# Two-layer trunk of retention, windowed attention, token mixing and gated FFN

A Trainium2 kernel in raw Bass, and a series of changes to it. Each change is traced through the code, then its result is given.

Each of two layers runs nine input panels, then token mixing, retention, attention, an output projection and a gated FFN, over 512 tokens plus 256 context tokens, which layer 1 takes only as keys and values. Weights and activations are split into a high part, made on Activation, and a low part, made on Pool or Vector, so that the tensor engine can form products in three passes. In the attention loop a unit is one query block and one key head: the tensor engine scores, Vector masks and scales, Activation exponentiates, and `s_at` and `stats` alternate by unit parity while the group norm of the retention result is interleaved. SBUF tensors of different phases share addresses through `overlay`, and the eight PSUM banks are reused by hand. Only explicit semaphore counts order the engines.

## The inputs

The reference program's inputs, by name, type and shape:

~~~text
x: float32 [1, 512, 1024]
c: float32 [1, 1024]
ctx: float32 [1, 256, 1024]
c_ctx: float32 [1024]
w_mod: float32 [2, 1024, 6144]
b_mod: float32 [2, 6144]
norm1_g: float32 [2, 1024]
norm2_g: float32 [2, 1024]
w_in: float32 [2, 1024, 2304]
ret_decay_f: float32 [2, 4]
ret_decay_b: float32 [2, 4]
ret_norm_g: float32 [2, 256]
attn_sink: float32 [2, 8]
cm_norm_g: float32 [2, 256]
cm_w_s: float32 [2, 4, 128, 128]
cm_b_s: float32 [2, 4, 128]
w_out: float32 [2, 1024, 1024]
w_gate: float32 [2, 1024, 2816]
w_up: float32 [2, 1024, 2816]
w_down: float32 [2, 2816, 1024]
final_norm_g: float32 [1024]
~~~

## The kernel

This version passes the check below. Parts that the changes do not touch are left out, as marked.

~~~python
from contextlib import ExitStack
import concourse.bass as bass
from concourse import mybir
F32 = mybir.dt.float32
F32R = mybir.dt.float32r
ALU = mybir.AluOpType
ACT = mybir.ActivationFunctionType
AX_X = mybir.AxisListType.X
P = 128
D = 1024
KC = D // P
DEPTH = 2
SX = 512
SC = 256
NT = SX + SC
HD = 64
EPS = 1e-6
SCALE = HD ** -0.5
FFN = 2816
FSTEPS = FFN // 256
IN_W = 2304
MASKED = -1e30
C_RQ, C_RK, C_RV, C_RG, C_AQ, C_AK, C_CU, C_CV = 0, 256, 512, 768, 1024, 1536, 1792, 2048
PANELS = ["rv", "rk", "akav", "rq", "cv", "cu", "aq0", "aq1", "rg"]
PANEL_COL = {"rv": C_RV, "rk": C_RK, "akav": C_AK, "rq": C_RQ, "cv": C_CV, "cu": C_CU, "rg": C_RG}
NP_IN = len(PANELS)
NP_CTX = 3
V_AT, CV_AT = 3, 6
R_N1, R_N2, R_NF, R_RN, R_CN, N_ROWS = 0, 16, 32, 40, 44, 48
N_BROWS = DEPTH * 48
K_EYE, K_ONES, K_BLK, K_SEL, K_MASK, K_MASK3, K_DIST, K_RC, K_RS = 0, 128, 256, 384, 386, 1026, 1538, 2434, 2946
K_ALL = 3458
DIST_W = 896
class Chain:
    def __init__(self, eng, sem):
        self.eng, self.sem, self.n, self.shift = eng, sem, 0, 0
    def then(self, ins):
        ins.then_inc(self.sem, 1)
        self.n += 1
        return ins
    def wait(self):
        self.eng.wait_ge(self.sem, self.n + self.shift)
    def link(self, ins):
        self.then(ins)
        self.wait()
        return ins
def trunk(nc, x, c, ctx_in, c_ctx, w_mod, b_mod, norm1_g, norm2_g, w_in, ret_decay_f, ret_decay_b, ret_norm_g,
          attn_sink, cm_norm_g, cm_w_s, cm_b_s, w_out, w_gate, w_up, w_down, final_norm_g, consts, out):
    stack = ExitStack()
    with stack:
        def sb(name, shape, dt=F32):
            return stack.enter_context(nc.sbuf_tensor(name, shape, dt))
        sems = {}
        def sem(name):
            if name not in sems:
                sems[name] = stack.enter_context(nc.semaphore(name))
            return sems[name]
        def overlay(specs, under=()):
            with ExitStack() as phase:
                for name, shape, dt in list(under) + list(specs):
                    t = phase.enter_context(nc.sbuf_tensor(name, shape, dt))
                    made[name] = t
            return [made[s[0]] for s in specs if not s[0].startswith("n")]
        made = {}
        K = sb("consts_sb", [P, K_ALL])
# ... lines 66 to 103 left out
        Z_DVE = (0, 4)
        Z_POOL = tuple(k for k in range(KC) if k not in Z_DVE)
        attn_base = [("aq", [P, 4, NT], F32), ("ak", [P, NT], F32), ("vtok", [P, 6, 384], F32)]
        attn_base += [("rg", [P, 2, NT], F32)]
        mix_base = attn_base + [("rq", [P, 2, NT], F32), ("rk", [P, 2, NT], F32), ("cu", [P, 2, NT], F32)]
        mixers = mix_base + [("cvt", [P, 6, 256], F32), ("vT", [P, 3, NT], F32), ("rtmp", [P, 2, SX], F32),
                             ("shuf", [P, SX], F32), ("cmst", [P, 2, 24], F32)]
        aq, ak, vtok, rg, rq, rk, cu, cvt, vT, rtmp, shuf, cmst = overlay(mixers)
        cmf = rtmp
        cmsq = vT[:, 0:2, :].rearrange("p a (t n) -> p (a t) n", n=256)
        T, TC, TD, Pm, osb = overlay([
            ("T", [P, 2, DIST_W], F32), ("TC", [P, 2, 640], F32), ("TD", [P, 640], F32), ("Pm", [P, 3, SX], F32),
            ("osb", [P, 2, NT], F32)],
            under=[(n + "_r", s, d) for n, s, d in mix_base])
        gn = Pm[:, :, :].rearrange("p a n -> p (a n)").rearrange("p (a n) -> p a n", a=2)
        oc, gsq = gn[:, 0, :], gn[:, 1, :]
        aqh, aql = zh[:, 2:6, :], zl[:, 2:6, :]
        akh, akl = (t[1][:, :, :].rearrange("p h n -> p (h n)")[:, 0:2 * NT].rearrange("p (g n) -> p g n", g=2)
                    for t in (wh, wl))
        s_at, pT = overlay([("s_at", [P, 2, 4, 640], F32), ("pT", [P, 5, SX], F32)],
                           under=[(n + "_a", s, d) for n, s, d in attn_base])
        hh, hl, gs, hf, raw_d, raw_m, wh_d, wl_d, wh_m, wl_m = overlay([
# ... lines 126 to 131 left out
        ps = stack.enter_context(nc.psum_tensor("ps", [P, 8, 512], F32))
        def parts(l_or_w):
            return [(0, SX, 0)] + ([(SX, NT, 1)] if l_or_w else [])
# ... lines 135 to 140 left out
        A_IN = [0, NP_IN + 4 + FSTEPS]
        A_OUT = [a + NP_IN for a in A_IN]
        A_GATE = [a + 4 for a in A_OUT]
        N_MODB = 2 * NP_IN
        B_UP = [N_MODB, N_MODB + FSTEPS]
        J_IN, J_FFN = 4, 4 + NP_IN
        def z_wait(eng, u, k):
            if k in Z_DVE:
                eng.wait_ge(sem("z_dve"), len(Z_DVE) * u + Z_DVE.index(k) + 1)
            else:
                eng.wait_ge(sem("z_pool"), len(Z_POOL) * u + Z_POOL.index(k) + 1)
        block = stack.enter_context(nc.Block())
        @block.sync
        def _(sp):
            def startup_panel(q):
                dst = [raw[0], raw[1], raw_s][q % 3]
                J, half = q // 2, q % 2
                sp.dma_start(dst[:, :].rearrange("p (j n) -> p j n", j=4),
                             mod_v[0][:, 4 * half:4 * half + 4, 512 * J:512 * J + 512]).then_inc(sem(f"st_ld{q % 3}"), 16)
# ... lines 160 to 167 left out
            for v, n in ((norm1_g.rearrange("l (k p) -> (l k) p", p=P), 16), (norm2_g.rearrange("l (k p) -> (l k) p", p=P), 16),
                         (final_norm_g.rearrange("(k p) -> k p", p=P), 8), (ret_norm_g.rearrange("l (k p) -> (l k) p", p=P), 4),
                         (cm_norm_g.rearrange("l (k p) -> (l k) p", p=P), 4)):
                sp.dma_start(rows_a[rows:rows + n, :], v).then_inc(sem("ld_small"), 16)
                rows += n
            sp.dma_start(rows_b[:, :], b_mod.rearrange("l (k p) -> (l k) p", p=P)).then_inc(sem("ld_small"), 16)
# ... lines 174 to 185 left out
            def a_free(a, first=False):
                sp.wait_ge(sem("st_hi" if first else "hiA"), 7 if first else 2 * a)
                sp.wait_ge(sem("st_lo" if first else "loA"), 7 if first else 2 * a)
# ... lines 189 to 214 left out
            def load_out(l, p):
                a_free(A_OUT[l] + p)
                dst = raw[0][:, :].rearrange("p (k n) -> p k n", k=KC)
                cols = slice(256 * p, 256 * p + 256)
                sp.dma_start(dst[:, 0:2, :], wout_v[l][:, 0:2, cols]).then_inc(sem(f"ld_out{l}"), 16)
                for part in range(2):
                    rows = w_out[l, 256 + 256 * part:512 + 256 * part, cols].rearrange("(k p) n -> p k n", p=HD)
                    sp.dma_start(dst[64 * part:64 * part + 64, 2:6, :], rows).then_inc(sem(f"ld_out{l}"), 16)
                sp.dma_start(dst[:, 6:8, :], wout_v[l][:, 6:8, cols]).then_inc(sem(f"ld_out{l}"), 16)
            def load_ffn(l, s):
                a_free(A_GATE[l] + s)
# ... lines 226 to 253 left out
            for l in range(DEPTH):
# ... lines 255 to 259 left out
                load_ffn(l, 0)
                sp.wait_ge(sem("use_a"), 2 * A_GATE[l])
                load_down(l, 0, first=True)
                if l == 0:
# ... lines 264 to 270 left out
                    load_down(l, s)
            for g in range(8):
                half, t = g // 4, g % 4
                sp.wait_ge(sem("fin_evac"), g + 1)
                sp.dma_start(out[0, P * t:P * t + P, 512 * half:512 * half + 512],
                             otok[:, t, 512 * half:512 * half + 512]).then_inc(sem("stored"), 16)
            sp.wait_ge(sem("stored"), 16 * 8)
        @block.gpsimd
        def _(pool):
            ch = Chain(pool, sem("pool_chain"))
            def lo(dst, src, hi, done):
                nc.gpsimd.tensor_tensor(dst, src, hi.bitcast(F32), ALU.subtract).then_inc(sem(done), 1)
            def raw_half(buf, h):
                return buf[:, :].rearrange("p (k j n) -> p j k n", k=KC, j=2)[:, h]
            def slot_half(t, h):
                return t[:, h, :].rearrange("p (k n) -> p k n", k=KC)
            def lo_a(a, h):
                pool.wait_ge(sem("hiA"), 2 * a + h + 1)
                lo(slot_half(wl[0], h), raw_half(raw[0], h), slot_half(wh[0], h), "loA")
            def lo_b(b, h):
                pool.wait_ge(sem("hiB"), 2 * b + h + 1)
                lo(slot_half(wl[1], h), raw_half(raw[1], h), slot_half(wh[1], h), "loB")
            def lo_modm(m, h):
                pool.wait_ge(sem("hiM"), m + 1)
                lo(wl_m[:, h, :], raw_m[:, 1024 * h:1024 * h + 1024], wh_m[:, h, :], "loM")
            def lo_down(l, s):
                for h in range(2):
                    pool.wait_ge(sem(f"hiD{l}"), 2 * s + h + 1)
                    lo(wl_d[:, h, :], raw_d[:, 1024 * h:1024 * h + 1024], wh_d[:, h, :], f"loD{l}")
            def norm(u, W):
                nxz = (norm_later if u else norm_start)[3]
                for k in Z_POOL:
                    pool.wait_ge(sem("nzf_rdy"), 8 * u + k + 1)
                    pool.wait_ge(sem("zh_rdy"), 8 * u + k + 1)
                    lo(zl[:, k, 0:W], nxz[:, k % 3, 0:W], zh[:, k, 0:W], "z_pool")
            lo_a(0, 0)
            lo_a(0, 1)
            norm(0, NT)
            with pool.Fori(1, NP_IN + 1) as a:
                lo_a(a, 0)
                lo_a(a, 1)
            for l in range(DEPTH):
                if l:
                    norm(2, NT)
                    with pool.Fori(A_IN[l] + 1, A_OUT[l] + 1) as a:
                        lo_a(a, 0)
                        lo_a(a, 1)
                pool.wait_ge(sem("loA"), 2 * A_OUT[l] + 2)
                for kv in range(2):
                    pool.wait_ge(sem(f"qk_hi{l}"), kv + 1)
                    rows, rest = slice(HD * kv, HD * kv + HD), slice(HD - HD * kv, P - HD * kv)
                    zeros = blk[rest, HD * kv:HD * kv + HD].unsqueeze(1).to_broadcast([HD, NT // HD, HD])
                    for t in (akh, akl):
                        ch.link(nc.gpsimd.tensor_tensor(t[rest, kv, :].rearrange("p (a n) -> p a n", n=HD), zeros, zeros,
                                                        ALU.subtract))
                    lo(akl[rows, kv, :], ak[rows, :], akh[rows, kv, :], f"qk_lo{l}")
                    pool.wait_ge(sem(f"qk_lo{l}"), kv + 1)
                for q in range(4):
                    W = NT if l == 0 else SX
                    pool.wait_ge(sem(f"qk_hi{l}"), 3 + q)
                    lo(aql[:, q, 0:W], aq[:, q, 0:W], aqh[:, q, 0:W], f"qk_lo{l}")
                with pool.Fori(A_OUT[l] + 1, A_GATE[l] + 1) as a:
                    lo_a(a, 0)
                    lo_a(a, 1)
                lo_b(B_UP[l], 0)
                lo_b(B_UP[l], 1)
# ... lines 337 to 357 left out
        def _(act):
            ch = Chain(act, sem("act_chain"))
            def copy(dst, src):
                return nc.scalar.activation(dst, src, ACT.Copy)
            def raw_half(buf, h):
                return buf[:, :].rearrange("p (k j n) -> p j k n", k=KC, j=2)[:, h]
            def slot_half(t, h):
                return t[:, h, :].rearrange("p (k n) -> p k n", k=KC)
            def hi_a(a, h, loaded, value, first=False):
# ... lines 367 to 369 left out
                else:
                    act.wait_ge(sem("use_a"), 2 * a + h - 1)
                copy(slot_half(wh[0], h), raw_half(raw[0], h)).then_inc(sem("hiA"), 1)
            def hi_modb(b, h, first=False):
                act.wait_ge(sem("ld_modb"), 16 * (b + 1))
                if first:
                    act.wait_ge(sem("st_use"), 8)
                else:
                    act.wait_ge(sem("use_b"), 2 * b + h - 1)
                copy(wh[1][:, h, :], raw[1][:, 1024 * h:1024 * h + 1024]).then_inc(sem("hiB"), 1)
            def hi_b(l, s, h):
                act.wait_ge(sem(f"ld_up{l}"), 16 * (s + 1))
                act.wait_ge(sem("use_b"), 2 * (B_UP[l] + s) + h - 1)
                copy(slot_half(wh[1], h), raw_half(raw[1], h)).then_inc(sem("hiB"), 1)
            def hi_modm(m, h, first=False, panel=None):
                act.wait_ge(sem("ld_modm"), 16 * (panel + 1))
                if not first:
                    act.wait_ge(sem("use_m"), m - 1)
                copy(wh_m[:, h, :], raw_m[:, 1024 * h:1024 * h + 1024]).then_inc(sem("hiM"), 1)
            def hi_down(l, s, first=False):
                act.wait_ge(sem(f"ld_down{l}"), 16 * (s + 1))
# ... lines 391 to 394 left out
                for h in range(2):
                    copy(wh_d[:, h, :], raw_d[:, 1024 * h:1024 * h + 1024]).then_inc(sem(f"hiD{l}"), 1)
            def square(u, k, W):
                nsq = (norm_later if u else norm_start)[0]
                if k >= 2:
                    act.wait_ge(sem("nacc_rdy"), 8 * u + k - 1)
                nc.scalar.activation(nsq[:, k % 2, 0:W], xT[:, k, 0:W], ACT.Square).then_inc(sem("nsq_rdy"), 1)
            def norm_root(u, W):
                nrb = (norm_later if u else norm_start)[2]
                act.wait_ge(sem("nvar_rdy"), u + 1)
                nc.scalar.activation(nrb[:, 0:W], nrb[:, 0:W], ACT.Sqrt).then_inc(sem("nrms_rdy"), 1)
# ... lines 406 to 439 left out
            for l in range(DEPTH):
                W = NT if l == 0 else SX
# ... lines 442 to 454 left out
                for p, name in enumerate(PANELS):
                    for h in range(2):
                        n = 2 * p + h
                        act.wait_ge(sem("use_a"), 2 * (a0 + p) + h + 1)
                        if p + 1 < NP_IN:
                            hi_a(a0 + p + 1, h, f"ld_in{l}", ld[p + 2])
# ... lines 461 to 465 left out
                        if is_rope:
# ... lines 467 to 469 left out
                            if rope_n >= 2:
                                act.wait_ge(sem(f"rope_done{l}"), rope_n - 1)
                            copy(rtmp[:, rope_n % 2, :], px).then_inc(sem(f"ev_in{l}"), 1)
                            rope_n += 1
                        else:
# ... lines 475 to 478 left out
                            if ctx:
                                nc.scalar.activation(dst[:, SX:NT], pc, func)
                            nc.scalar.activation(dst[:, 0:SX], px, func).then_inc(sem(f"ev_in{l}"), 1)
                        if l == 0 and h == 0:
                            hi_modb(2 * p + 1, 0)
# ... lines 484 to 491 left out
                    if p == V_AT:
                        for v in range(3):
                            act.wait_ge(sem(f"vtr_mm{l}"), v + 1)
                            cols = slice(P * v, P * v + P)
                            copy(vtok[:, 4:6, cols], ps[:, 7, 0:SC].rearrange("p (t n) -> p t n", t=2))
                            copy(vtok[:, 0:4, cols], ps[:, 5 + v % 2, :].rearrange("p (t n) -> p t n", t=4)).then_inc(sem(f"vtr_ev{l}"), 1)
                    if p == CV_AT:
                        for v in range(2):
                            act.wait_ge(sem(f"vtr_mm{l}"), 4 + v)
                            cols = slice(P * v, P * v + P)
                            if l == 0:
                                copy(cvt[:, 4:6, cols], ps[:, 7, 0:SC].rearrange("p (t n) -> p t n", t=2))
                            copy(cvt[:, 0:4, cols], ps[:, 5 + v % 2, :].rearrange("p (t n) -> p t n", t=4)).then_inc(sem(f"vtr_ev{l}"), 1)
                def tables(h):
                    act.wait_ge(sem(f"T_arg{l}"), h + 1)
                    i, b = l * 4 + h, h % 2
                    nc.scalar.activation(T[:, b, :], T[:, b, :], ACT.Exp)
                    nc.scalar.activation(TC[:, b, :], dist[:, 0:640], ACT.Exp, bias=blg[:, i:i + 1], scale=lg[:, i:i + 1])
                    if h:
                        act.wait_ge(sem(f"T_done{l}"), h)
                    nc.scalar.activation(TD[:, :], dist[:, 0:640], ACT.Exp, bias=blg[:, 8 + i:9 + i],
                                         scale=nlg[:, 8 + i:9 + i]).then_inc(sem(f"T_exp{l}"), 1)
                tables(0)
                e = 0
                for c0, c1, s in parts(l == 0):
                    for r in range(2):
                        act.wait_ge(sem(f"cm_f{l}"), e + 1)
                        copy(zh[:, 6 + r, c0:c1], cmf[:, e % 2, 0:c1 - c0]).then_inc(sem(f"cm_hi{l}"), 1)
                        e += 1
                for h in range(4):
                    if h:
                        tables(h)
                    else:
                        act.wait_ge(sem("use_a"), 2 * A_OUT[l])
                        act.wait_ge(sem("use_b"), 2 * B_UP[l])
                        act.wait_ge(sem(f"rope_done{l}"), 9)
                        for kv in range(2):
                            rows = slice(HD * kv, HD * kv + HD)
                            copy(akh[rows, kv, :], ak[rows, :]).then_inc(sem(f"qk_hi{l}"), 1)
                        for q in range(4):
                            copy(aqh[:, q, 0:W], aq[:, q, 0:W]).then_inc(sem(f"qk_hi{l}"), 1)
                    if h % 2:
                        r = h // 2
                        act.wait_ge(sem(f"ret_pv{l}"), (r + 1) * (16 if l == 0 else 12))
                        if l == 0:
                            copy(osb[:, r, SX:NT], ps[:, 6, 0:SC])
                        copy(osb[:, r, 0:SX], ps[:, 5, :]).then_inc(sem(f"osb_rdy{l}"), 1)
                gn_jobs = [(r, c0, c1) for r in range(2) for c0, c1, s in parts(l == 0)]
                def gn_square(j):
                    if j < len(gn_jobs):
                        n = gn_jobs[j][2] - gn_jobs[j][1]
                        act.wait_ge(sem(f"oc_rdy{l}"), j + 1)
                        nc.scalar.activation(gsq[:, 0:n], oc[:, 0:n], ACT.Square).then_inc(sem(f"gsq_rdy{l}"), 1)
                def gn_root(j):
                    if j < len(gn_jobs):
                        r, c0, c1 = gn_jobs[j]
                        act.wait_ge(sem(f"gvar_rdy{l}"), j + 1)
                        nc.scalar.activation(gsq[:, 0:c1 - c0], gsq[:, 0:c1 - c0], ACT.Sqrt).then_inc(sem(f"gstd_rdy{l}"), 1)
                        act.wait_ge(sem(f"ret_f{l}"), j + 1)
                        copy(zh[:, r, c0:c1], oc[:, 0:c1 - c0]).then_inc(sem(f"ret_hi{l}"), 1)
                blocks = list(range(4)) + ([4, 5] if l == 0 else [])
                units = [(i, kv) for i in blocks for kv in range(2)]
                g = 0
                def softmax(u):
                    i, kv = units[u]
                    wd = len(local(i)) * P + SC
                    act.wait_ge(sem(f"at_nb{l}"), u + 1)
                    nc.scalar.activation(stats[:, u % 2, 12:16], stats[:, u % 2, 8:12], ACT.Exp)
                    for c in range(4):
                        last = nc.scalar.activation(s_at[:, u % 2, c, 0:wd], s_at[:, u % 2, c, 0:wd], ACT.Exp,
                                                    bias=stats[:, u % 2, 4 + c:5 + c],
                                                    accum_out=stats[:, u % 2, 16 + c:17 + c])
                    last.then_inc(sem(f"at_exp{l}"), 1)
                def local(i):
                    return list(range(max(i - 1, 0), min(i + 1, 3) + 1)) if i < 4 else []
                def after(u):
                    nonlocal g
                    i, kv = units[u]
                    for kk in range(len(local(i)) + 2):
                        act.wait_ge(sem(f"at_tr{l}"), g + 1)
                        if kk == 0 and u:
                            act.wait_ge(sem(f"at_o{l}"), u)
                        copy(pT[:, kk, :], ps[:, 5 + g % 2, :]).then_inc(sem(f"at_pt{l}"), 1)
                        g += 1
                    if kv == 1:
                        act.wait_ge(sem(f"at_o{l}"), u + 1)
                        copy(zh[:, 2:6, P * i:P * i + P], ps[:, 7, :].rearrange("p (c q) -> p c q", c=4)).then_inc(sem(f"at_hi{l}"), 1)
                for u in range(len(units)):
                    softmax(u)
                    gn_square(u)
                    if u:
                        after(u - 1)
                    gn_root(u)
                after(len(units) - 1)
                for p in range(4):
                    for h in range(2):
                        a = A_OUT[l] + p + 1
                        if p < 3:
                            hi_a(a, h, f"ld_out{l}", 64 * (p + 2))
                        else:
                            hi_a(a, h, f"ld_gate{l}", 16)
                        if p or h:
# ... lines 594 to 604 left out
                def chunk(s, h, par):
                    n = 2 * s + h
                    act.wait_ge(sem("use_b"), 2 * (B_UP[l] + s) + h + 1)
                    act.wait_ge(sem(f"ev_h{l}"), n + 1)
                    nc.scalar.activation(gs[:, 0:SX], ps[:, 3 * h, :], ACT.Silu).then_inc(sem(f"gs_rdy{l}"), 1)
                    if l == 0:
                        nc.scalar.activation(gs[:, SX:NT], ps[:, 3 * h + 2, 0:SC], ACT.Silu).then_inc(sem(f"gs_rdy{l}"), 1)
                    return n
                def chunk_hi(s, h, par):
                    n = 2 * s + h
                    act.wait_ge(sem(f"ev_h{l}"), n + 2)
                    copy(hh[:, par, h, 0:W], hf[:, 0:W]).then_inc(sem(f"hh_rdy{l}"), 1)
                def ffn_step(s, par, first=False, last=False, first_down=False):
                    if not first:
# ... lines 619 to 638 left out
                W = NT if l == 0 else SX
# ... lines 640 to 645 left out
            for half in range(2):
                for t in range(4):
                    g = 4 * half + t
                    act.wait_ge(sem("fin_mm"), g + 1)
                    copy(otok[:, t, 512 * half:512 * half + 512], ps[:, 2 + g % 2, :]).then_inc(sem("fin_evac"), 1)
        @block.vector
        def _(dve):
            ch = Chain(dve, sem("dve_chain"))
            V = nc.vector
            def mod_copy(*done):
                dve.wait_ge(sem(done[0]), done[1])
                V.tensor_copy(modrow[:, :], ps[0:4, MODBANK[0], :]).then_inc(sem("modrow_rdy"), 1)
            MODBANK, MODCOLS = [4], [7]
# ... lines 659 to 681 left out
            def norm_parts(W):
                return [(0, SX, 0)] + ([(SX, NT, 1)] if W == NT else [])
# ... lines 684 to 689 left out
            def norm_recip(u, W):
                nrb = (norm_later if u else norm_start)[2]
                dve.wait_ge(sem("nrms_rdy"), u + 1)
                ch.link(V.reciprocal(nrb[:, 0:W], nrb[:, 0:W]))
            def start_scaled(k):
                ch.then(V.tensor_tensor(xr_start[:, k, :], xT[:, k, :], norm_start[2][:, :], ALU.mult))
            def log_decay_a():
                dve.wait_ge(sem("ld_small"), 16 * 18)
                ch.link(V.tensor_scalar(lt3[:, :], dec[:, :], -1.0, None, ALU.mult))
                V.tensor_tensor(lt1[:, :], dec[:, :], lt3[:, :], ALU.max).then_inc(sem("lg_ax"), 1)
# ... lines 700 to 765 left out
                def lo(k):
                    if k in Z_DVE:
                        dve.wait_ge(sem("nzf_rdy"), 8 * u + k + 1)
                        dve.wait_ge(sem("zh_rdy"), 8 * u + k + 1)
                        V.tensor_tensor(zl[:, k, 0:W], nxz[:, k % 3, 0:W], zh[:, k, 0:W].bitcast(F32), ALU.subtract
                                        ).then_inc(sem("z_dve"), 1)
# ... lines 772 to 788 left out
            for l in range(DEPTH):
                W = NT if l == 0 else SX
# ... lines 791 to 797 left out
                G = 4 * nt
                cv = cvt[:, 0:nt, :].rearrange("p t (g d) -> p (t g) d", d=HD)
                sq = cmsq[:, 0:nt, :].rearrange("p t (g d) -> p (t g) d", d=HD)
                def wide(i):
                    return cmst[:, i, 0:G].unsqueeze(2).to_broadcast([P, G, HD])
# ... lines 803 to 890 left out
                def gn_centre(j):
                    if j < len(gn_jobs):
                        r, c0, c1 = gn_jobs[j]
                        dve.wait_ge(sem(f"gmean_mm{l}"), j + 1)
                        V.tensor_tensor(oc[:, 0:c1 - c0], osb[:, r, c0:c1], ps[:, 4, 0:c1 - c0], ALU.subtract
                                        ).then_inc(sem(f"oc_rdy{l}"), 1)
                def gn_scale(j):
                    if j < len(gn_jobs):
                        r, c0, c1 = gn_jobs[j]
                        n = c1 - c0
                        dve.wait_ge(sem(f"gvar_mm{l}"), j + 1)
                        V.tensor_scalar(gsq[:, 0:n], ps[:, 4, 0:n], EPS, None, ALU.add).then_inc(sem(f"gvar_rdy{l}"), 1)
                        dve.wait_ge(sem(f"gstd_rdy{l}"), j + 1)
                        ch.link(V.reciprocal(gsq[:, 0:n], gsq[:, 0:n]))
                        ch.link(V.tensor_tensor(oc[:, 0:n], oc[:, 0:n], gsq[:, 0:n], ALU.mult))
                        g = vcol[:, R_RN + 2 * l + r:R_RN + 2 * l + r + 1]
                        V.scalar_tensor_tensor(oc[:, 0:n], oc[:, 0:n], g, rg[:, r, c0:c1], ALU.mult, ALU.mult
                                               ).then_inc(sem(f"ret_f{l}"), 1)
                def gn_lo(j):
                    if 0 <= j < len(gn_jobs):
                        r, c0, c1 = gn_jobs[j]
                        dve.wait_ge(sem(f"ret_f{l}"), j + 1)
                        dve.wait_ge(sem(f"ret_hi{l}"), j + 1)
                        V.tensor_tensor(zl[:, r, c0:c1], oc[:, 0:c1 - c0], zh[:, r, c0:c1].bitcast(F32), ALU.subtract
                                        ).then_inc(sem(f"ret_lo{l}"), 1)
                        dve.wait_ge(sem(f"ret_lo{l}"), j + 1)
                blocks = list(range(4)) + ([4, 5] if l == 0 else [])
                units = [(i, kv) for i in blocks for kv in range(2)]
                def local(i):
                    return list(range(max(i - 1, 0), min(i + 1, 3) + 1)) if i < 4 else []
                def scores(u):
                    i, kv = units[u]
                    nl = P * len(local(i))
                    wd = nl + SC
                    mask = {0: K_MASK + P, 3: K_MASK3}.get(i, K_MASK if i < 4 else K_MASK + 384)
                    if u >= 2:
                        dve.wait_ge(sem(f"at_tr{l}"), sum(len(local(i2)) + 2 for i2, _ in units[:u - 1]))
                    for c in range(4):
                        hd = 4 * kv + c
                        dve.wait_ge(sem(f"at_sc{l}"), 4 * u + c + 1)
                        pair = ps[:, 2 * (c % 2):2 * (c % 2) + 2, :].rearrange("p b n -> p (b n)")
                        V.tensor_tensor_reduce(s_at[:, u % 2, c, 0:wd], pair[:, SX - nl:SX + SC], K[:, mask:mask + wd], SCALE,
                                               sinkb[:, 8 * l + hd:8 * l + hd + 1], ALU.add, ALU.max,
                                               stats[:, u % 2, c:c + 1]).then_inc(sem(f"at_max{l}"), 1)
                    dve.wait_ge(sem(f"at_max{l}"), 4 * u + 4)
                    ch.link(V.tensor_scalar(stats[:, u % 2, 4:8], stats[:, u % 2, 0:4], -1.0, None, ALU.mult))
                    V.tensor_tensor(stats[:, u % 2, 8:12], sinkb[:, 8 * l + 4 * kv:8 * l + 4 * kv + 4], stats[:, u % 2, 4:8],
                                    ALU.add).then_inc(sem(f"at_nb{l}"), 1)
                def weights(u):
                    i, kv = units[u]
                    wd = P * len(local(i)) + SC
                    dve.wait_ge(sem(f"at_exp{l}"), u + 1)
                    ch.link(V.tensor_tensor(stats[:, u % 2, 16:20], stats[:, u % 2, 16:20], stats[:, u % 2, 12:16], ALU.add))
                    ch.link(V.reciprocal(stats[:, u % 2, 16:20], stats[:, u % 2, 16:20]))
                    for c in range(4):
                        last = V.tensor_scalar(s_at[:, u % 2, c, 0:wd], s_at[:, u % 2, c, 0:wd],
                                               stats[:, u % 2, 16 + c:17 + c], None, ALU.mult)
                    last.then_inc(sem(f"at_p{l}"), 1)
                def rest(u):
                    i, kv = units[u]
                    if kv:
                        dve.wait_ge(sem(f"at_hi{l}"), u // 2 + 1)
                        q = slice(P * i, P * i + P)
                        V.tensor_tensor(zl[:, 2:6, q], ps[:, 7, :].rearrange("p (c q) -> p c q", c=4),
                                        zh[:, 2:6, q].bitcast(F32), ALU.subtract).then_inc(sem(f"at_lo{l}"), 1)
                for u in range(len(units)):
                    scores(u)
                    gn_lo(u - 1)
                    gn_centre(u)
                    weights(u)
                    if u:
                        rest(u - 1)
                    gn_scale(u)
                rest(len(units) - 1)
                for p in range(4):
                    for h in range(2):
                        n = 2 * p + h
                        dve.wait_ge(sem("use_a"), 2 * (A_OUT[l] + p) + h + 1)
                        for c0, c1, s in parts(l == 0):
                            last = V.scalar_tensor_tensor(xT[:, n, c0:c1], ps[:, h + 2 * s, 0:c1 - c0],
                                                          modcol[:, 48 * l + 16 + n, s:s + 1], xT[:, n, c0:c1], ALU.mult, ALU.add)
                        last.then_inc(sem(f"ev_out{l}"), 1)
                        if n:
# ... lines 974 to 1034 left out
        def _(pe):
            MM, TR = nc.tensor.matmul, nc.tensor.transpose
            MODBANK, MODCOLS = [4], [7]
# ... lines 1038 to 1044 left out
            def mod_finish(J):
                pe.wait_ge(sem("modrow_rdy"), J + 1)
                for i in range(4):
                    last = MM(ps[:, MODCOLS[0], 256 + 2 * i:258 + 2 * i], modrow[0:4, P * i:P * i + P], sel, start=True, stop=True)
                last.then_inc(sem("mod_fin"), 1)
# ... lines 1050 to 1074 left out
            for q in range(8):
                J = q // 2
# ... lines 1077 to 1095 left out
            def panel_half(a, h, ctx, norm_u=None):
                pe.wait_ge(sem("loA"), 2 * a + h + 1)
                three_pass(wh[0], wl[0], h, (ps[:, h, :], ps[:, h + 2, 0:SC]), ctx, norm_u).then_inc(sem("use_a"), 1)
            for l in range(DEPTH):
                W = NT if l == 0 else SX
                if l:
                    norm(2 * l, NT)
                def in_step(p, ctx, first=False):
                    for h in range(2):
                        if not first:
                            pe.wait_ge(sem(f"ev_in{l}"), 2 * p + h - 1)
                        panel_half(A_IN[l] + p, h, ctx, 2 * l if first and h == 0 else None)
                        if l == 0:
# ... lines 1109 to 1111 left out
                            for hh_ in range(2):
                                pe.wait_ge(sem("lo_modb"), 2 * b + hh_ + 1)
                                last = mod_half(2 * h + hh_, wh[1][:, hh_, :], wl[1][:, hh_, :])
                                last.then_inc(sem("use_b"), 1)
                in_step(0, True, first=True)
                with pe.Fori(1, NP_CTX) as p:
                    in_step(p, True)
                in_step(NP_CTX, l == 0)
                def to_tokens(v, slot, ctx, order):
                    pe.wait_ge(sem(f"ev_in{l}"), order)
                    if v:
                        pe.wait_ge(sem(f"vtr_ev{l}"), v)
# ... lines 1124 to 1133 left out
                    in_step(p, l == 0)
                for v in range(2):
                    to_tokens(3 + v, v, l == 0, 10)
                pe.wait_ge(sem(f"vtr_ev{l}"), 5)
                with pe.Fori(CV_AT + 1, NP_IN) as p:
                    in_step(p, l == 0)
                if l == 0:
                    mod_finish(J_IN + NP_IN - 1)
                pe.wait_ge(sem("cm_vn"), l + 1)
                if l == 0:
                    pe.wait_ge(sem("modcol_rdy"), J_IN + NP_IN)
                for s in range(2 if l == 0 else 1):
                    for r in range(2):
                        for t in range((4, 2)[s]):
                            for g2 in range(2):
                                cols = (0, SC * r)[s] + P * t
                                last = MM(ps[64 * g2:64 * g2 + 64, (5 + r, 7)[s], cols:cols + P],
                                          cvt[:, 4 * s + t, P * r + HD * g2:P * r + HD * g2 + HD],
                                          wsT[:, l, P * (2 * r + g2):P * (2 * r + g2) + P], start=True, stop=True)
                last.then_inc(sem("cm_mm"), 1)
                jobs = [(h, c, s) for h in range(4) for c, s in
                        [(c, 0) for c in range(6)] + ([(c, 1) for c in (4, 5)] if l == 0 else [])]
                pe.wait_ge(sem(f"rope_done{l}"), 9)
                pe.wait_ge(sem(f"ev_in{l}"), 2 * NP_IN)
                def score(j):
                    h, c, s = jobs[j]
                    b, r = 64 * (h % 2), h // 2
                    q = slice(0, SX) if s == 0 else slice(SX, NT)
                    if j >= 3:
                        pe.wait_ge(sem(f"ret_p{l}"), j - 2)
                    MM(ps[:, j % 3, 0:q.stop - q.start], rk[b:b + 64, r, P * c:P * c + P], rq[b:b + 64, r, q],
                       start=True, stop=True).then_inc(sem(f"ret_sc{l}"), 1)
                def value(j):
                    h, c, s = jobs[j]
                    b = 64 * (h % 2)
                    n = (SX, SC)[s]
                    first = c == (0, 4)[s]
                    if h == 2 and first and s == 0:
                        pe.wait_ge(sem(f"osb_rdy{l}"), 1)
                    if j == 0:
                        pe.wait_ge(sem(f"cm_lo{l}"), 4 if l == 0 else 2)
                    pe.wait_ge(sem(f"ret_p{l}"), j + 1)
                    last = MM(ps[b:b + 64, 5 + s, 0:n], vtok[:, c, HD * h:HD * h + HD], Pm[:, j % 3, 0:n],
                              start=first, stop=(c == 5))
                    last.then_inc(sem(f"ret_pv{l}"), 1)
                for j in range(len(jobs)):
                    score(j)
                    if j >= 2:
                        value(j - 2)
                value(len(jobs) - 2)
                value(len(jobs) - 1)
                gn_jobs = [(r, c0, c1) for r in range(2) for c0, c1, s in parts(l == 0)]
                def gn_mean(j):
                    if j < len(gn_jobs):
                        r, c0, c1 = gn_jobs[j]
                        pe.wait_ge(sem(f"osb_rdy{l}"), r + 1)
                        if j:
                            pe.wait_ge(sem(f"gvar_rdy{l}"), j)
                        MM(ps[:, 4, 0:c1 - c0], blk, osb[:, r, c0:c1], start=True, stop=True).then_inc(sem(f"gmean_mm{l}"), 1)
                def gn_var(j):
                    if j < len(gn_jobs):
                        n = gn_jobs[j][2] - gn_jobs[j][1]
                        pe.wait_ge(sem(f"gsq_rdy{l}"), j + 1)
                        MM(ps[:, 4, 0:n], blk, gsq[:, 0:n], start=True, stop=True).then_inc(sem(f"gvar_mm{l}"), 1)
                blocks = list(range(4)) + ([4, 5] if l == 0 else [])
                units = [(i, kv) for i in blocks for kv in range(2)]
                pe.wait_ge(sem(f"osb_rdy{l}"), 2)
                pe.wait_ge(sem(f"qk_lo{l}"), 6)
                def local(i):
                    return list(range(max(i - 1, 0), min(i + 1, 3) + 1)) if i < 4 else []
                def scores(u):
                    i, kv = units[u]
                    loc = local(i)
                    nl = P * len(loc)
                    for c in range(4):
                        if 4 * u + c >= 2:
                            pe.wait_ge(sem(f"at_max{l}"), 4 * u + c - 1)
                        blk_q = slice(P * i, P * i + P)
                        areas = [(ps[:, 2 * (c % 2) + 1, 0:SC], slice(SX, NT))]
                        if loc:
                            areas.insert(0, (ps[:, 2 * (c % 2), SX - nl:SX], slice(P * loc[0], P * loc[0] + nl)))
                        for dst, keys in areas:
                            MM(dst, aqh[:, c, blk_q], akh[:, kv, keys], start=True, stop=False)
                            MM(dst, aqh[:, c, blk_q], akl[:, kv, keys], start=False, stop=False)
                            last = MM(dst, aql[:, c, blk_q], akh[:, kv, keys], start=False, stop=True)
                        last.then_inc(sem(f"at_sc{l}"), 1)
                g = 0
                def values(u):
                    nonlocal g
                    i, kv = units[u]
                    chunks = local(i) + [4, 5]
                    pe.wait_ge(sem(f"at_p{l}"), u + 1)
                    g0 = g
                    for kk in range(len(chunks)):
                        if g >= 2:
                            pe.wait_ge(sem(f"at_pt{l}"), g - 1)
                        for c in range(4):
                            last = TR(ps[:, 5 + g % 2, P * c:P * c + P], s_at[:, u % 2, c, P * kk:P * kk + P], eye)
                        last.then_inc(sem(f"at_tr{l}"), 1)
                        g += 1
                    if kv == 0 and i:
                        pe.wait_ge(sem(f"at_lo{l}"), i)
                    for kk, tile in enumerate(chunks):
                        pe.wait_ge(sem(f"at_pt{l}"), g0 + kk + 1)
                        last = MM(ps[64 * kv:64 * kv + 64, 7, :], vtok[:, tile, 256 + HD * kv:256 + HD * kv + HD], pT[:, kk, :],
                                  start=(kk == 0), stop=(kk == len(chunks) - 1))
                    last.then_inc(sem(f"at_o{l}"), 1)
                for u in range(len(units)):
                    scores(u)
                    gn_mean(u)
                    if u:
                        values(u - 1)
                    gn_var(u)
                values(len(units) - 1)
                pe.wait_ge(sem(f"at_lo{l}"), len(blocks))
                pe.wait_ge(sem(f"ret_lo{l}"), len(gn_jobs))
                def out_step(p, first=False):
                    for h in range(2):
                        if not first:
                            pe.wait_ge(sem(f"ev_out{l}"), 2 * p + h - 1)
                        panel_half(A_OUT[l] + p, h, l == 0)
                out_step(0, first=True)
# ... lines 1256 to 1281 left out
                def ffn_step(s, par, first=False):
# ... lines 1283 to 1287 left out
                    for h in range(2):
                        pe.wait_ge(sem("loA"), 2 * a + h + 1)
                        pe.wait_ge(sem(f"ev_h{l}"), 2 * s + h) if not first else None
                        last = three_pass(wh[0], wl[0], h, (ps[:, 3 * h, :], ps[:, 3 * h + 2, 0:SC]), l == 0,
                                          2 * l + 1 if first and h == 0 else None)
                        last.then_inc(sem("use_a"), 1)
                        if l == 0 and h:
                            ffn_mod(s, 1)
# ... lines 1296 to 1298 left out
                        last = three_pass(wh[1], wl[1], h, (ps[:, 3 * h + 1, :], ps[:, 3 * h + 2, SC:2 * SC]), l == 0)
                        last.then_inc(sem("use_b"), 1)
                        if l == 0 and h == 0:
                            if not first:
# ... lines 1303 to 1327 left out
_INS = ['x', 'c', 'ctx', 'c_ctx', 'w_mod', 'b_mod', 'norm1_g', 'norm2_g', 'w_in', 'ret_decay_f', 'ret_decay_b',
# ... lines 1329 to 1352 left out
def kernel(**inputs):
# ... lines 1354 to 1358 left out
    for name in _INS:
        a = _np.ascontiguousarray(inputs[name])
        arrays[f"in_{name}_dram"] = a
        args.append(nc.dram_tensor(f"in_{name}_dram", a.shape, F32, kind="ExternalInput").ap())
    arrays["consts_dram"] = shape_constants()
    args.append(nc.dram_tensor("consts_dram", (P, K_ALL), F32, kind="ExternalInput").ap())
    args.append(nc.dram_tensor("out_0_dram", (1, SX, D), F32, kind="ExternalOutput").ap())
# ... lines 1366 to 1369 left out
~~~

## The check

Each version is built for the chip and then run in the instruction-level simulator with its race detector on. The run must end, and the outputs must be finite and agree with the reference within bounds. A version can fail by a data race (a PSUM bank conflict among them), a semaphore race, a deadlock, NaN or inf, wrong values, a read of memory that it has not written, or a refusal by the build. The simulator fills memory that was never written with NaN and refuses most reads of bytes that still belong to an earlier tile.

## Change 1, to the kernel above

~~~diff
--- before.py
+++ after.py
@@ -581,6 +581,7 @@
                     gn_square(u)
                     if u:
                         after(u - 1)
+                    softmax(u)
                     gn_root(u)
                 after(len(units) - 1)
                 for p in range(4):
@@ -957,10 +958,13 @@
                     scores(u)
                     gn_lo(u - 1)
                     gn_centre(u)
-                    weights(u)
                     if u:
-                        rest(u - 1)
+                        weights(u - 1)
+                    if u >= 2:
+                        rest(u - 2)
                     gn_scale(u)
+                weights(len(units) - 1)
+                rest(len(units) - 2)
                 rest(len(units) - 1)
                 for p in range(4):
                     for h in range(2):
~~~

The change adds a second call of softmax(u), after after(u - 1), in the Activation loop, and on Vector runs weights and rest one unit later. Two things are to be checked: whether s_at and the sums in stats hold each score's exponential taken exactly once when weights reads them, and whether the at_exp count that weights waits for marks the end of all Activation work on that unit.

`softmax(u)` writes Exp of `stats[:, u % 2, 8:12]` into columns 12 to 15, then replaces four slices of `s_at` by their Exp, with sums in columns 16 to 19. The second call repeats all five on the same unit, so each score is exponentiated twice. Its only wait, `act.wait_ge(sem(f"at_nb{l}"), u + 1)`, was already met by the first call.

For u = 0 only `gn_square(0)` lies between the calls. It waits for `oc_rdy` at 1, raised by `gn_centre(0)` behind `gmean_mm`, which rests on `osb_rdy`, raised before the first call. None of these follows the first Exp, so the second write of columns 12 to 15 is unordered after the first: a race on `stats`.

`at_exp` rises twice per unit while `weights(u)` waits for u + 1, so `weights(1)` passes on two calls for unit 0. That comes later: `gn_scale(0)` holds Vector for `gstd_rdy`, raised after both calls. On a chip columns 12 to 15 get equal values again; the doubled exponential would spoil the result.

Verdict: it fails with a data race.

Result: the version failed with a data race.

~~~text
RaceCondition: Single-core race (core 0)
WRITE(stats) without proper synchronization with prior op WRITE(stats) which is Activation instruction #176, but this WRITE is only synchronized with Activation instructions through #175.
Prior Instruction I-1126 : ACT Activation wait:S[at_nb0]>=1 out=[dt.float32@stats_set+12:[[40, 128], [1, 4]]] in=[dt.float32@stats_set+8:[[40, 128], [1, 4]], 0, 1, 0] func=ActivationFunctionType.Exp 
Current Instruction I-1134 : ACT Activation wait:S[at_nb0]>=1 out=[dt.float32@stats_set+12:[[40, 128], [1, 4]]] in=[dt.float32@stats_set+8:[[40, 128], [1, 4]], 0, 1, 0] func=ActivationFunctionType.Exp 
~~~

## Change 2, to the kernel above

~~~diff
--- before.py
+++ after.py
@@ -111,9 +111,9 @@
         aq, ak, vtok, rg, rq, rk, cu, cvt, vT, rtmp, shuf, cmst = overlay(mixers)
         cmf = rtmp
         cmsq = vT[:, 0:2, :].rearrange("p a (t n) -> p (a t) n", n=256)
-        T, TC, TD, Pm, osb = overlay([
-            ("T", [P, 2, DIST_W], F32), ("TC", [P, 2, 640], F32), ("TD", [P, 640], F32), ("Pm", [P, 3, SX], F32),
-            ("osb", [P, 2, NT], F32)],
+        T, TC, TD, osb, Pm = overlay([
+            ("T", [P, 2, DIST_W], F32), ("TC", [P, 2, 640], F32), ("TD", [P, 640], F32), ("osb", [P, 2, NT], F32),
+            ("Pm", [P, 3, SX], F32)],
             under=[(n + "_r", s, d) for n, s, d in mix_base])
         gn = Pm[:, :, :].rearrange("p a n -> p (a n)").rearrange("p (a n) -> p a n", a=2)
         oc, gsq = gn[:, 0, :], gn[:, 1, :]
~~~

The change swaps the order in which osb and Pm are allocated in the overlay, so each takes a new address. Two things are to be checked: whether every write of osb comes after the last read of the rtmp bytes that cmf names, and whether Pm, with its views oc and gsq, stays clear of bytes still needed in shuf, cmst, s_at and pT.

Count fp32 columns from the overlays' common start. `mix_base` takes 12288. In the first overlay `rtmp` is 16128–17152, `shuf` runs to 17664 and `cmst` to 17712. In the second, `TD` ends at 16000, `osb` takes 16000–17536 and `Pm` 17536–19072. `osb` is written only once `ret_pv` reaches 16, or 12 in layer 1. That needs `value(0)`, which waits for `cm_lo` at 4 or 2, one per piece of `cmf`. A low part is `cmf` less the copied high part, so each `cm_lo` count also follows Activation's `cm_hi` copy. Rope's use of `rtmp`, and of `shuf`, whose first 384 columns `osb` also takes, ended at `rope_done` 9, before `score`. The last 128 columns of `vT`, under `osb` too, were transposed before `vtr_ev` reached 5, for which the tensor engine waits earlier still. So the writes come last.

`Pm` covers the last 128 columns of `shuf` and all of `cmst`. It is filled between `ret_sc` and `ret_p`, and `score` stands behind `rope_done` and `cm_vn`, when rope and the `cvt` normalisation are over. `s_at` is 7680–12800 and `pT` 12800–15360, both below `Pm`. `oc` and `gsq` fill 17536–19072, clear of `osb`, and `gn_mean` follows `osb_rdy` at 2, after every `value`.

Verdict: it passes the check.

Result: the version passed the check.

## Change 3, to the kernel above

~~~diff
--- before.py
+++ after.py
@@ -512,30 +512,30 @@
                     nc.scalar.activation(TD[:, :], dist[:, 0:640], ACT.Exp, bias=blg[:, 8 + i:9 + i],
                                          scale=nlg[:, 8 + i:9 + i]).then_inc(sem(f"T_exp{l}"), 1)
                 tables(0)
+                def copy_out(r):
+                    act.wait_ge(sem(f"ret_pv{l}"), (r + 1) * (16 if l == 0 else 12))
+                    if l == 0:
+                        copy(osb[:, r, SX:NT], ps[:, 6, 0:SC])
+                    copy(osb[:, r, 0:SX], ps[:, 5, :]).then_inc(sem(f"osb_rdy{l}"), 1)
+                tables(1)
                 e = 0
                 for c0, c1, s in parts(l == 0):
                     for r in range(2):
                         act.wait_ge(sem(f"cm_f{l}"), e + 1)
                         copy(zh[:, 6 + r, c0:c1], cmf[:, e % 2, 0:c1 - c0]).then_inc(sem(f"cm_hi{l}"), 1)
                         e += 1
-                for h in range(4):
-                    if h:
-                        tables(h)
-                    else:
-                        act.wait_ge(sem("use_a"), 2 * A_OUT[l])
-                        act.wait_ge(sem("use_b"), 2 * B_UP[l])
-                        act.wait_ge(sem(f"rope_done{l}"), 9)
-                        for kv in range(2):
-                            rows = slice(HD * kv, HD * kv + HD)
-                            copy(akh[rows, kv, :], ak[rows, :]).then_inc(sem(f"qk_hi{l}"), 1)
-                        for q in range(4):
-                            copy(aqh[:, q, 0:W], aq[:, q, 0:W]).then_inc(sem(f"qk_hi{l}"), 1)
-                    if h % 2:
-                        r = h // 2
-                        act.wait_ge(sem(f"ret_pv{l}"), (r + 1) * (16 if l == 0 else 12))
-                        if l == 0:
-                            copy(osb[:, r, SX:NT], ps[:, 6, 0:SC])
-                        copy(osb[:, r, 0:SX], ps[:, 5, :]).then_inc(sem(f"osb_rdy{l}"), 1)
+                act.wait_ge(sem("use_a"), 2 * A_OUT[l])
+                act.wait_ge(sem("use_b"), 2 * B_UP[l])
+                act.wait_ge(sem(f"rope_done{l}"), 9)
+                for kv in range(2):
+                    rows = slice(HD * kv, HD * kv + HD)
+                    copy(akh[rows, kv, :], ak[rows, :]).then_inc(sem(f"qk_hi{l}"), 1)
+                for q in range(4):
+                    copy(aqh[:, q, 0:W], aq[:, q, 0:W]).then_inc(sem(f"qk_hi{l}"), 1)
+                tables(2)
+                copy_out(0)
+                tables(3)
+                copy_out(1)
                 gn_jobs = [(r, c0, c1) for r in range(2) for c0, c1, s in parts(l == 0)]
                 def gn_square(j):
                     if j < len(gn_jobs):
@@ -1154,7 +1154,6 @@
                 jobs = [(h, c, s) for h in range(4) for c, s in
                         [(c, 0) for c in range(6)] + ([(c, 1) for c in (4, 5)] if l == 0 else [])]
                 pe.wait_ge(sem(f"rope_done{l}"), 9)
-                pe.wait_ge(sem(f"ev_in{l}"), 2 * NP_IN)
                 def score(j):
                     h, c, s = jobs[j]
                     b, r = 64 * (h % 2), h // 2
@@ -1170,8 +1169,6 @@
                     first = c == (0, 4)[s]
                     if h == 2 and first and s == 0:
                         pe.wait_ge(sem(f"osb_rdy{l}"), 1)
-                    if j == 0:
-                        pe.wait_ge(sem(f"cm_lo{l}"), 4 if l == 0 else 2)
                     pe.wait_ge(sem(f"ret_p{l}"), j + 1)
                     last = MM(ps[b:b + 64, 5 + s, 0:n], vtok[:, c, HD * h:HD * h + HD], Pm[:, j % 3, 0:n],
                               start=first, stop=(c == 5))
@@ -1199,6 +1196,7 @@
                 units = [(i, kv) for i in blocks for kv in range(2)]
                 pe.wait_ge(sem(f"osb_rdy{l}"), 2)
                 pe.wait_ge(sem(f"qk_lo{l}"), 6)
+                pe.wait_ge(sem(f"cm_lo{l}"), 4 if l == 0 else 2)
                 def local(i):
                     return list(range(max(i - 1, 0), min(i + 1, 3) + 1)) if i < 4 else []
                 def scores(u):
@@ -1240,10 +1238,12 @@
                     last.then_inc(sem(f"at_o{l}"), 1)
                 for u in range(len(units)):
                     scores(u)
-                    gn_mean(u)
+                    if u % 2 == 0:
+                        gn_mean(u // 2)
                     if u:
                         values(u - 1)
-                    gn_var(u)
+                    if u % 2 == 0:
+                        gn_var(u // 2)
                 values(len(units) - 1)
                 pe.wait_ge(sem(f"at_lo{l}"), len(blocks))
                 pe.wait_ge(sem(f"ret_lo{l}"), len(gn_jobs))
~~~

The change moves tables(1) ahead of the cm_hi copies, drops the ev_in wait before score, moves the cm_lo wait past value, and issues gn_mean and gn_var every second unit. Two things are to be checked: whether score and value write ps only after earlier results there are read, and whether gn_mean and gn_var come early enough for every wait in gn_centre and scores to end.

`score(0)` to `score(2)` have no `ret_p` wait and write banks 0, 1 and 2. The last panel, `rg` at p = 8, leaves its second half in bank 1 through `ps[:, h, :]`, and Activation reads it with the activation that raises `ev_in` to 18. The tensor engine's own wait in `in_step` asks for 2 * 8 + 1 - 1 = 16. `rope_done` at 9 ends with `aq1`, panel 7, again 16; `cm_vn` rests on Activation's `cm_std`, which is raised before `rg`'s second half is read. Bank 0's read stands ahead of `hi_modb(2 * p + 1, 0)`, which `lo_modb` covers. Bank 1's read has no such order, so `score(1)` can write bank 1 during it. The Trainium skill's page "PSUM — Partial Sum Buffer" names that a hardware collision.

The second place holds a deadlock. In unit 1 `gn_centre(1)` waits for `gmean_mm` at 2, now raised in unit 2 after `scores(2)`. There c = 2 waits for `at_max` at 9; Vector has given 8 and gives the ninth only after `gn_centre(1)`. `score(1)` stands earlier in the tensor engine's program, so the race is met first.

Verdict: it fails with a data race.

Result: the version failed with a data race.

~~~text
PsumBankConflict: PSUM bank conflict (core 0): PE WRITE(ps) and the earlier Activation READ(ps) both use PSUM bank 1, partitions 0-31, and nothing orders them: the earlier instruction is Activation instruction #149 and engine PE is only synchronized with Activation instructions through #146. Two engines may not access one 2048-byte PSUM bank within the same 32-partition quadrant at the same time, reads included and whether or not their bytes overlap (here partitions 0-127 on Activation and 0-127 on PE): the bank is one single-ported RAM per partition and the hardware does not arbitrate. On trn2 the NEFF runs to completion and NRT reports TRAINIUM_NC_ERROR_TYPE_PSUM_COLLISION (NRT_EXEC_COMPLETED_WITH_ERR, code 1004), a colliding read can return corrupted data and a colliding Activation or DVE write is mostly dropped; measured for every pairing of a PE write, an Activation read or write and a DVE read or write in one block, clean across quadrants and across banks. Order the two with a semaphore wait, or put them on different banks. (neuron-cc's scheduler fences such pairs, in a pass concourse does not run; Tile serializes the accesses to each PSUM bank.)
[cut]
~~~

## Change 4, to the kernel above

~~~diff
--- before.py
+++ after.py
@@ -1140,6 +1140,7 @@
                 if l == 0:
                     mod_finish(J_IN + NP_IN - 1)
                 pe.wait_ge(sem("cm_vn"), l + 1)
+                pe.wait_ge(sem(f"ev_in{l}"), 2 * NP_IN)
                 if l == 0:
                     pe.wait_ge(sem("modcol_rdy"), J_IN + NP_IN)
                 for s in range(2 if l == 0 else 1):
@@ -1147,7 +1148,7 @@
                         for t in range((4, 2)[s]):
                             for g2 in range(2):
                                 cols = (0, SC * r)[s] + P * t
-                                last = MM(ps[64 * g2:64 * g2 + 64, (5 + r, 7)[s], cols:cols + P],
+                                last = MM(ps[64 * g2:64 * g2 + 64, (3 + r, 7)[s], cols:cols + P],
                                           cvt[:, 4 * s + t, P * r + HD * g2:P * r + HD * g2 + HD],
                                           wsT[:, l, P * (2 * r + g2):P * (2 * r + g2) + P], start=True, stop=True)
                 last.then_inc(sem("cm_mm"), 1)
~~~

The change makes the tensor engine wait for the last ev_in before the cvt-by-wsT matmuls and sends their s = 0 results to ps banks 3 and 4 instead of 5 and 6. Two things are to be checked: whether banks 3 and 4 hold nothing still unread at that point, and whether the code that waits for cm_mm reads the banks that are now written.

In layer 0 bank 3 last holds the context part of `rg`'s second half, from `ps[:, h + 2, 0:SC]`. Activation reads it just ahead of the activation that raises `ev_in` to 18, and the added wait asks for 2 * NP_IN = 18. Bank 4 is `MODBANK`; `mod_finish` waits for `modrow_rdy`, which the copy of `ps[0:4, MODBANK[0], :]` raises. Both banks are therefore already read when the new matmuls write them.

The results for s = 0 used to stand in banks 5 and 6, and those for s = 1 in bank 7. The kernel is correct in that form, so the code behind `cm_mm` that forms `cmf` takes its s = 0 input from banks 5 and 6. Both hunks touch only the tensor engine's lines, so that code still reads 5 and 6.

Those banks now hold what `to_tokens(3 + v, v, l == 0, 10)` left, the transposed `cv` that Activation copied from `ps[:, 5 + v % 2, :]` into `cvt`. These values are finite and settled, so nothing races. `zh[:, 6 + r, 0:SX]` is built from raw `cv` instead of mixed tokens, and the output is wrong.

Verdict: it gives wrong values.

Result: the version gave wrong values.

~~~text
output 0 (1, 512, 1024): relative error 1.299e+00 (under 2e-2 is asked for); farthest at (0, 357, 136): -19.256990432739258 for 13.52487564086914
~~~
